# A change to a kernel

A Trainium2 kernel in raw Bass. Each change is traced through the code before it is run; then its result is given, and at the end why.

## The inputs

From the reference program:

~~~python
D_MODEL = 1024
BATCH = 1
SEQ = 256
DEPTH = 1
N_MIXERS = 2
EPS = 1e-5
CONV_WIDTH = 31
CONF_INNER = D_MODEL
SSM_EXPAND = 2
D_INNER = SSM_EXPAND * D_MODEL
SSM_HEAD_DIM = 64
SSM_HEADS = D_INNER // SSM_HEAD_DIM
SSM_GROUPS = 8
SSM_STATE = 128
SSM_CONV = 4
SSD_CHUNK = 128
SSM_CONV_DIM = D_INNER + 2 * SSM_GROUPS * SSM_STATE
SSM_IN_WIDTH = 2 * D_INNER + 2 * SSM_GROUPS * SSM_STATE + SSM_HEADS
N_EXPERTS = 32
TOP_K = 4
D_FF = D_MODEL
SWIGLU_LIMIT = 7.0
SWIGLU_ALPHA = 1.702
MOE_BLOCK = 256
kernel_name = 'hybrid_conformer_mamba2_moe_adaln'
~~~

The reference program's inputs, by name, type and shape:

~~~text
x: float32 [1, 256, 1024]
c: float32 [1, 1024]
ada_w: float32 [1, 1024, 6144]
ada_b: float32 [1, 6144]
mix_norm_g: float32 [1, 1024]
ffn_norm_g: float32 [1, 1024]
conf_pw1_w: float32 [1, 1024, 2048]
conf_pw1_b: float32 [1, 2048]
conf_dw_w: float32 [1, 31, 1024]
conf_dw_b: float32 [1, 1024]
conf_ln_g: float32 [1, 1024]
conf_ln_b: float32 [1, 1024]
conf_pw2_w: float32 [1, 1024, 1024]
conf_pw2_b: float32 [1, 1024]
ssm_in_w: float32 [0, 1024, 6176]
ssm_conv_w: float32 [0, 4, 4096]
ssm_conv_b: float32 [0, 4096]
ssm_dt_bias: float32 [0, 32]
ssm_a_log: float32 [0, 32]
ssm_d: float32 [0, 32]
ssm_norm_g: float32 [0, 2048]
ssm_out_w: float32 [0, 2048, 1024]
router_w: float32 [1, 1024, 32]
router_b: float32 [1, 32]
exp_w1: float32 [1, 32, 1024, 2048]
exp_b1: float32 [1, 32, 2048]
exp_w2: float32 [1, 32, 1024, 1024]
exp_b2: float32 [1, 32, 1024]
final_norm_g: float32 [1024]
~~~

## The kernel

This version passes the check below. Parts that the changes do not touch are left out, as marked.

~~~python
from contextlib import ExitStack
import concourse.bass as bass
from concourse import mybir
F32 = mybir.dt.float32
BF16 = mybir.dt.bfloat16
I32 = mybir.dt.int32
U32 = mybir.dt.uint32
ALU = mybir.AluOpType
ACT = mybir.ActivationFunctionType
AX = mybir.AxisListType
P = 128
EPS = 1e-5
# ... lines 13 to 15 left out
SMALL = 32
MIDDLE = 64
WIDE = 128
RING = 12
# ... lines 20 to 23 left out
def build_trunk(nc, x, c, ada_w, ada_b, mix_g, ffn_g, pw1_w, pw1_b, dw_w, dw_b, ln_g, ln_b,
                pw2_w, pw2_b, router_w, router_b, exp_w1, exp_b1, exp_w2, exp_b2, final_g, out):
    T, D = x.shape[1], x.shape[2]
    E = router_w.shape[2]
    F = exp_w2.shape[2]
    TAPS = dw_w.shape[1]
    PAD = TAPS - 1
    KT = D // P
    TT = T // P
    H = F // 2
    EXTRA = 8
    NCH = 12
# ... lines 36 to 43 left out
    CH_EXP = len(stream)
    assert E == 32 and T == 2 * WIDE and D == 1024 and NCH == RING and CH_EXP % RING == 0
    ctx = ExitStack()
    with ctx:
        def sb(name, shape, dt=F32):
            return ctx.enter_context(nc.sbuf_tensor(name, shape, dt))
        def sem(name):
            return ctx.enter_context(nc.semaphore(name))
        ring = sb("ring", [P, RING, 2048])
        ffn_rows = sb("ffn_rows", [P, 2, D])
        a2_row, sh2_row = ffn_rows[:, 0, :], ffn_rows[:, 1, :]
        hT = sb("hT", [P, KT, T])
        h2 = hT[:, :, :].rearrange("p k s -> p (k s)").rearrange("p (t d) -> p t d", t=TT)
# ... lines 57 to 87 left out
        act = sb("act", [P, F])
# ... lines 89 to 95 left out
        lnvar = act[:, 0:T]
        stat = onehot[:, :, :, :].rearrange("p b t c -> p (b t c)")
        modrow = [actT[:, 4 * n:4 * n + 4, :].rearrange("p q c -> p (q c)") for n in range(2)]
        ysb = sb("ysb", [P, 2, H])
        cact = sb("cact", [P, KT])
        cwide = sb("cwide", [P, KT, 32])
        ada_rows = [ysb[:, n, :] for n in range(2)]
        modcol = sb("modcol", [P, 2 * KT])
        a1 = sb("a1", [P, KT])
        ssq2 = sb("ssq2", [P, TT, 2])
        base2 = sb("base2", [P, TT])
# ... lines 107 to 113 stand in the diff
        pw2b_row = g2half[0:64, :]
        ffng_row = sb("ffng_row", [64, H])
        g2full = sb("g2full", [P, D])
        rw = sb("rw", [P, KT, E])
        rb_row = sb("rb_row", [P, E])
        ident = sb("ident", [P, P])
        mean_of = sb("mean_of", [P, P])
        ones_bf = sb("ones_bf", [P, P], BF16)
        before = sb("before", [P, P], BF16)
        iota_s = sb("iota_s", [P, P // SMALL, SMALL])
        iota_m = sb("iota_m", [P, P // MIDDLE, MIDDLE])
        iota_w = sb("iota_w", [P, WIDE])
        iota_e = sb("iota_e", [P, E])
# ... lines 127 to 129 left out
        topi = sb("topi", [P, TT, 8], U32)
# ... lines 131 to 143 left out
        extras = sb("extras", [P, 1], I32)
        slot = sb("slot", [P, TT, E + 2])
        gate = sb("gate", [P, TT, E + 2])
        bsel = sb("bsel", [3 * E, E + 2], BF16)
        extra_n = sb("extra_n", [P, 1])
        ranked = sb("ranked", [P, E])
        ranked_e = sb("ranked_e", [P, E], U32)
        key = sb("key", [P, E])
        tie = sb("tie", [P, E])
        seq = sb("seq", [P, E + 2], I32)
# ... lines 154 to 159 stand in the diff
        bias_of = sb("bias_of", [3 * E, 2, WIDE], BF16)
        ssq = sb("ssq", [P, TT])
        fin = sb("fin", [P, TT])
        frstd = sb("frstd", [P, TT])
        fgain = hT[:, 0:4, :].rearrange("p k s -> p (k s)")
        first = sb("first", [P, E])
# ... lines 166 to 172 stand in the diff
        s_rw, s_ab, s_b2, s_fng, s_out = sem("rw_in"), sem("ada_rows_in"), sem("b2_in"), sem("fng_in"), sem("out_done")
        s_rows1, s_rows2 = sem("rows_of_g1_spread"), sem("rows_of_g2_spread")
        landed = [sem(f"landed{n}") for n in range(RING)]
        used = sem("chunks_used")
        s_const, s_const_v = sem("const_ready"), sem("const_v_ready")
        p_c, p_vec, p_dw, p_x, v_vec, v_dw = (sem(n) for n in
            ("c_turned", "vec_turned", "dw_turned", "xn_turned", "vcol_ready", "dwcol_ready"))
        s_sq, s_fr0, s_diag = sem("x_squared"), sem("x_root"), sem("diagonals_ready")
        p_st, s_root, s_rstd = sem("stat_ready"), sem("root_ready"), sem("rstd_ready")
        s_cact, s_cwide = sem("cact_ready"), sem("cwide_ready")
        s_bhi, s_brest, s_bmid, s_b1s = sem("b1_high"), sem("b1_rest"), sem("b1_middle"), sem("b1_split")
        s_row, p_row, s_mod, s_h = sem("modrow_ready"), sem("modrow_turned"), sem("mod_ready"), sem("h_ready")
        s_glu, s_u, s_sv, s_sa, s_tapw, p_taps, s_pad = (sem(n) for n in
            ("glu_ready", "u_ready", "u_shifted_by_dve", "u_shifted_by_act", "tap_weights_ready", "pe_taps_done", "pads_zeroed"))
        s_conv, s_csq, s_stat, s_m2, s_var = (sem(n) for n in
            ("conv_ready", "conv_squared", "sums_ready", "mean_squared", "variance_ready"))
        s_cent, s_silu, s_eye = sem("centred"), sem("silu_ready"), sem("eye_ready")
        s_nrm = sem("ln_normed")
        p_y, s_x2, s_sq2, s_root2, s_h2 = sem("pw2_done"), sem("x2_ready"), sem("x2_squared"), sem("x2_root"), sem("h2_ready")
        s_base = sem("mean_square_of_half")
        s_sp, s_ident = sem("u_shifted_by_gpsimd"), sem("identity_ready")
        s_next, s_xtv, s_counts = sem("second_expert_known"), sem("h2T_ready_by_dve"), sem("counts_copied")
        s_gbias, p_xt, s_xt = sem("gated_bias_row"), sem("h2_turned"), sem("h2T_ready")
        p_log, s_logit, s_hi, s_rest, s_mid = sem("logits_done"), sem("logit_ready"), sem("h_hi"), sem("h_rest"), sem("h_mid")
        s_negm, s_prob, s_mask, p_pos, s_tab = sem("negmax_ready"), sem("prob_ready"), sem("mask_ready"), sem("pos_done"), sem("tables_ready")
        s_lov, s_gate, p_gT, s_gT, s_b2z = (sem(n) for n in
            ("h_lo", "gate_ready", "gate_turned", "gateT_ready", "b2_rows_zeroed"))
        dve = sem("vector_steps")
        pool_s = sem("gpsimd_steps")
        sel_ready, xg_done, xg_ready, oT_done, oT_ready = (sem(n) for n in
            ("select_ready", "gathered", "xg_ready", "onehot_turned", "onehotT_ready"))
        g_clamped, sig_ready, act_ready, aT_done, aT_ready = (sem(n) for n in
            ("g_clamped", "sigmoid_ready", "act_ready", "act_turned", "actT_ready"))
        y_ready, sc_done, acc_done, u_clamped, mid_act = (sem(n) for n in
            ("y_ready", "scattered", "accumulated", "u_clamped", "glu_product"))
        s_fin2, s_gain = sem("final_scaled_1"), sem("gain_applied")
        s_xcol, x_sel, s_seq = sem("extra_columns"), sem("extra_selected"), sem("sequence_ready")
        s_sum, s_ssq, s_fr, s_fin, s_ff = sem("sum_ready"), sem("sumsq_ready"), sem("final_root"), sem("final_scaled"), sem("final_rstd")
        block = ctx.enter_context(nc.Block())
        C0, MG, PB1, DB, LG, LB, AB, VECS = 0, 8, 16, 32, 40, 48, 56, 72
        def w_slot(n):
            return ring[:, n % RING, :]
        def chunk_in(n):
            return landed[n % RING], 16 * (n // RING + 1)
        def class_of(eng, at):
            return eng.value_load(wide[0:1, bass.ds(at, 1)], min_val=0, max_val=1)
        SIZES = [(MIDDLE, WIDE), (SMALL, MIDDLE)]
        REST = (SMALL, WIDE)
        COPIES = [(j, g) for j in range(SHIFTS) for g in range(NB)]
        DVE_COPIES, POOL_COPIES, ACT_COPIES = COPIES[0:4], COPIES[4:10], COPIES[10:16]
        TOPS = E // 2 - 1
        THIRD = TOPS // 3
# ... lines 225 to 236 left out
        def _(sp):
            sp.dma_start(acc[:, :, :], x[0].rearrange("(t p) d -> p t d", p=P)).then_inc(s_x, 16)
            pw1_v = pw1_w[0].rearrange("(k p) (h n) -> p h k n", p=P, h=2)
            for n, (what, k) in enumerate(stream):
                if n >= RING:
                    sp.wait_ge(used, n - RING + 1)
                dst = w_slot(n)
                if what == "ada":
                    src = ada_w[0, (k % KT) * P:(k % KT + 1) * P, k // KT * 2048:(k // KT + 1) * 2048]
                elif what == "pw1":
                    dst = dst.rearrange("p (h k n) -> p h k n", h=2, k=KT)
                    src = pw1_v[:, :, :, k * P:(k + 1) * P]
                else:
                    dst = dst.rearrange("p (a n) -> p a n", a=2)
                    two = slice(2 * k * P, (2 * k + 2) * P)
                    rows = {"pw2": pw2_w[0, two, :], "sc2": ada_w[0, two, 4 * D:5 * D],
                            "g2": ada_w[0, two, 5 * D:6 * D]}[what]
                    src = rows.rearrange("(a p) n -> p a n", p=P)
                sp.dma_start(dst, src).then_inc(landed[n % RING], 16)
                if n == KT - 1:
                    sp.wait_ge(s_pad, 1)
                    for q in range(PE_STEPS):
                        for h in range(2):
                            sp.dma_start(dwrow[16 * q:16 * q + 16, h, :, :],
                                         dw_w[0, SHIFTS * q:SHIFTS * q + SHIFTS, h * 512:(h + 1) * 512].rearrange(
                                             "j (g c) -> g j c", c=BLK)).then_inc(s_dw, 16)
                    sp.dma_start(dwlate, dw_w[0, PE_STEPS * SHIFTS:TAPS, :]).then_inc(s_dw, 16)
                if n == RING - 1:
                    sp.dma_start(rw[:, :, :], router_w[0].rearrange("(k p) e -> p k e", p=P)).then_inc(s_rw, 16)
                    sp.dma_start(rb_row[:, :], router_b[0].partition_broadcast(P)).then_inc(s_rw, 16)
                    sp.dma_start(b1f, exp_b1[0]).then_inc(s_b1, 16)
                    for g in range(2):
                        for j in range(4):
                            at = 2 * D + j * H if g == 0 else 5 * D + j * H if j < 2 else 4 * D + (j - 2) * H
                            sp.dma_start(ada_rows[g][32 * j:32 * j + 32, :],
                                         ada_b[0, at:at + H].partition_broadcast(32)).then_inc(s_ab, 16)
                    for j in range(2):
                        sp.dma_start(ffng_row[32 * j:32 * j + 32, :],
                                     ffn_g[0, j * H:(j + 1) * H].partition_broadcast(32)).then_inc(s_ab, 16)
                        sp.dma_start(pw2b_row[32 * j:32 * j + 32, :],
                                     pw2_b[0, j * H:(j + 1) * H].partition_broadcast(32)).then_inc(s_ab, 16)
                    sp.wait_ge(s_b2z, 1)
                    for r in range(2):
# ... lines 280 to 290 stand in the diff
                        src = w2_rows[bass.ds(e, 1), q - KT, :, :].rearrange("e p n -> (e p) n")
                    sp.dma_start(dst, src).then_inc(landed[q], 16)
# ... lines 293 to 299 stand in the diff
                expert(i, e)
            more = sp.value_load(extras[0:1, 0:1], min_val=0, max_val=EXTRA)
            with sp.If(more > 0):
                with sp.Fori(0, more) as i:
                    e = sp.value_load(eidx[0:1, bass.ds(i, 1)], min_val=0, max_val=E - 1)
                    expert(i + E, e)
            for t in range(TT):
                sp.wait_ge(s_fin if t == 0 else s_fin2, 1)
                sp.dma_start(out[0, t * P:(t + 1) * P, :], acc[:, t, :]).then_inc(s_out, 16)
            sp.wait_ge(s_out, 16 * TT)
        @block.gpsimd
        def _(pool):
            n = [0]
            def step(ins):
                n[0] += 1
                ins.then_inc(pool_s, 1)
            step(pool.memset(ident[:, :], 0.0))
            step(pool.memset(before[:, :], 1.0))
# ... lines 318 to 326 left out
            pool.iota(iota_s[:, :, :], pattern=[[0, P // SMALL], [1, SMALL]], base=0, channel_multiplier=0,
                      allow_small_or_imprecise_dtypes=True).then_inc(s_const, 1)
            pool.iota(iota_e[:, :], pattern=[[1, E]], base=0, channel_multiplier=0,
# ... lines 330 to 339 left out
            def spread(to, row, landing):
                for j in range(2):
                    pool.partition_broadcast(to[:, j * H:(j + 1) * H], row[32 * j:32 * j + 1, :]).then_inc(landing, 1)
# ... lines 343 to 348 left out
            spread(a2_row, modrow[1][0:64, :], s_rows2)
# ... lines 350 to 352 left out
        def _(a):
            n = [0]
            def step(ins):
                n[0] += 1
                ins.then_inc(act_s, 1)
                return n[0]
# ... lines 359 to 378 left out
            a.wait_ge(used, number["ada", KT - 1] + 1)
# ... lines 380 to 394 left out
            for t in range(KT):
                a.wait_ge(used, number["pw1", t] + 1)
# ... lines 397 to 414 left out
            a.activation(b1s[0:E, :], b1f, ACT.Copy).then_inc(s_bhi, 1)
# ... lines 416 to 428 left out
            def h2T_out(t, r, b):
                a.wait_ge(p_xt, 2 * t + r + 1)
                a.wait_ge(p_log if t else s_b1s, 1)
                a.activation(h2T[:, 4 * r:4 * r + 4, :], bank[b][:, :].rearrange("p (k s) -> p k s", k=4),
                             ACT.Copy).then_inc(s_xt, 1)
            def high(t, r):
                a.wait_ge(s_h2, 2 * t + r + 1)
# ... lines 436 to 443 left out
            h2T_out(0, 1, 6)
            high(0, 0)
            high(0, 1)
            mid(0, 0)
            mid(0, 1)
            squared(1, 0)
            squared(1, 1)
            rooted(1)
            high(1, 0)
            h2T_out(1, 0, 1)
# ... lines 454 to 460 stand in the diff
                             accum_out=psum4[:, t:t + 1]).then_inc(s_prob, 1)
            def xg_out(cnt, b, m):
                a.wait_ge(xg_done, cnt)
                if m == WIDE:
                    a.activation(xg[:, b, 0:4, :], bank[4][:, :].rearrange("p (k s) -> p k s", k=4), ACT.Copy)
                    a.activation(xg[:, b, 4:8, :], bank[5][:, :].rearrange("p (k s) -> p k s", k=4),
                                 ACT.Copy).then_inc(xg_ready, 1)
                else:
                    a.activation(xg[:, b, :, 0:m], bank[4][:, 0:KT * m].rearrange("p (k s) -> p k s", k=KT),
                                 ACT.Copy).then_inc(xg_ready, 1)
            def oT_out(cnt, b):
                a.wait_ge(oT_done, cnt)
# ... lines 473 to 494 left out
                return after
            a.wait_ge(s_tab, 1)
            w0 = a.value_load(wide[0:1, 1:2], min_val=0, max_val=1)
            either(a, w0, SIZES[0], lambda m: xg_out(1, 0, m))
            a.activation(fin[:, 1:2], eps[:, :], ACT.Sigmoid)
            a.wait_ge(s_seq, 1)
            w1 = a.value_load(wide[0:1, 2:3], min_val=0, max_val=1)
            either(a, w0, SIZES[0], lambda m: sigmoids(0, m))
            either(a, w1, SIZES[1], lambda m: xg_out(2, 1, m))
            oT_out(1, 0)
# ... lines 505 to 510 stand in the diff
                for j in range(UNROLL):
                    cur = item(it, j, cur)
            more = a.value_load(extras[0:1, 0:1], min_val=0, max_val=EXTRA)
            with a.If(more > 0):
                with a.Fori(0, more) as i:
                    xw = a.value_load(xwide[0:1, bass.ds(i, 1)], min_val=0, max_val=1)
                    oT_out(i + (E + 2), 0)
                    either(a, xw, REST, lambda m: xg_out(i + (E + 2), 0, m))
                    either(a, xw, REST, lambda m: sigmoids(i * 2 + 2 * E, m))
                    either(a, xw, REST, lambda m: actT_out(i * 2 + 2 * E, m))
# ... lines 521 to 532 left out
        def _(v):
            n = [0]
            def step(ins):
                n[0] += 1
                ins.then_inc(dve, 1)
                return n[0]
            def link(ins):
                v.wait_ge(dve, step(ins))
            v.memset(dwrow, 0.0).then_inc(s_pad, 1)
            step(v.memset(ones_bf[:, :], 1.0))
            step(v.memset(mean_of[:, :], 1.0 / D))
            step(v.memset(slot[:, :, :], -1.0))
            link(v.memset(gate[:, :, :], 0.0))
            step(v.memset(bsel[:, :], 0.0))
            step(v.memset(gate[:, :, 0:1], 1.0))
            step(v.memset(wide[:, :], 0))
            step(v.memset(seq[:, 0:1], 0))
            step(v.memset(seq[:, 1:2], 1))
            step(v.memset(seq[:, E + 1:E + 2], E + 1))
# ... lines 552 to 554 left out
            v.memset(ushift, 0.0).then_inc(s_pad, 1)
            v.wait_ge(dve, n[0])
            v.wait_ge(s_const_v, 1)
            v.wait_ge(s_fr0, 1)
            link(v.reciprocal(frstd[:, :], fin[:, :]))
            v.wait_ge(s_ident, 1)
            for t in range(TT):
                v.tensor_scalar(diag[:, t, :], ident[:, :], frstd[:, t:t + 1], None, ALU.mult).then_inc(s_diag, 1)
            v.wait_ge(s_cact, 1)
            v.tensor_copy(cwide[:, :, :], cact[:, :].unsqueeze(2).to_broadcast([P, KT, 32])).then_inc(s_cwide, 1)
            v.wait_ge(s_const, 5)
# ... lines 566 to 573 stand in the diff
                v.wait_ge(s_root, k)
                v.reciprocal(rstd, root).then_inc(s_rstd, 1)
                v.wait_ge(s_rstd, k)
            def over_tiles(ap, k):
                return ap.unsqueeze(1).to_broadcast([P, k, T])
            def normed(k):
                return bank[3 + k // 2][:, (k % 2) * T:(k % 2 + 1) * T]
            v.wait_ge(v_vec, 1)
            v.wait_ge(p_row, 1)
            turned = bank[0][:, :].rearrange("p (q j r) -> p j q r", q=4, j=4)[:, :, :, 0]
            v.tensor_tensor(modcol[:, :].rearrange("p (j q) -> p j q", j=4), turned,
                            vcol[:, AB:AB + 16].rearrange("p (j q) -> p j q", j=4), ALU.add).then_inc(s_mod, 1)
            v.wait_ge(s_mod, 1)
            link(v.scalar_tensor_tensor(out=a1[:, :], in0=modcol[:, KT:2 * KT], scalar=1.0, in1=vcol[:, MG:MG + KT],
                                        op0=ALU.add, op1=ALU.mult))
            v.wait_ge(p_x, 1)
            for k in range(KT):
                v.tensor_scalar(hT[:, k, :], normed(k), a1[:, k:k + 1], modcol[:, k:k + 1],
                                ALU.mult, ALU.add).then_inc(s_h, 1)
# ... lines 593 to 599 left out
            def tap_weights(t):
# ... lines 601 to 603 left out
                v.tensor_tensor(taps_w[:, t % 2, 0:PE_STEPS, :, :],
                                wcol[:, t // 4, 0:PE_STEPS, at:at + NB].unsqueeze(3).to_broadcast([P, PE_STEPS, NB, BLK]),
                                eye[:, :].unsqueeze(1).unsqueeze(1).to_broadcast([P, PE_STEPS, NB, BLK]),
                                ALU.mult).then_inc(s_tapw, 1)
            def gated(t):
# ... lines 609 to 612 left out
                v.scalar_tensor_tensor(out=ubuf[:, t % 2, UB:UB + T], in0=bank[1 + t % 2][:, 0:T],
                                       scalar=vcol[:, PB1 + t:PB1 + t + 1], in1=glu[:, t % 2, :],
                                       op0=ALU.add, op1=ALU.mult).then_inc(s_u, 1)
# ... lines 616 to 623 left out
            def late_taps(t):
                last = [0, 0]
                for m in range(LATE):
# ... lines 627 to 630 left out
                    if m < 2:
                        first = v.tensor_scalar(late[:, side, :], seen, w, vcol[:, DB + t:DB + t + 1] if side else 0.0,
                                                ALU.mult, ALU.add)
                        last[side] = step(first)
                    else:
                        v.wait_ge(dve, last[side])
                        last[side] = step(v.scalar_tensor_tensor(out=late[:, side, :], in0=seen, scalar=w,
                                                                 in1=late[:, side, :], op0=ALU.mult, op1=ALU.add))
                v.wait_ge(dve, n[0])
                link(v.tensor_tensor(conv[:, t, :], late[:, 0, :], late[:, 1, :], ALU.add))
            def all_taps(t):
                v.wait_ge(p_taps, t + 1)
                v.tensor_tensor(conv[:, t, :], conv[:, t, :], bank[3 + t % 2][:, 0:T], ALU.add).then_inc(s_conv, 1)
            def sums(t):
# ... lines 645 to 649 left out
                else:
                    v.wait_ge(s_stat, t)
                    v.tensor_tensor(stat[:, 0:T], stat[:, 0:T], conv[:, t, :], ALU.add)
                    v.tensor_tensor(stat[:, T:2 * T], stat[:, T:2 * T], csq[:, t % 2, :], ALU.add).then_inc(s_stat, 1)
# ... lines 654 to 675 left out
            for q in range(4):
# ... lines 677 to 679 left out
                v.tensor_tensor(conv[:, 2 * q:2 * q + 2, :], conv[:, 2 * q:2 * q + 2, :],
                                over_tiles(rstd, 2), ALU.mult).then_inc(s_nrm, 1)
            v.wait_ge(s_ab, 16 * 12)
            v.wait_ge(used, number["ada", 2 * KT - 1] + 1)
            v.tensor_tensor(modrow[0], bank[6][:, :], ada_rows[0], ALU.add).then_inc(s_row, 1)
            v.wait_ge(s_row, 2)
            v.wait_ge(s_nrm, 4)
            v.tensor_tensor(gbias_row, modrow[0][0:64, :], pw2b_row, ALU.mult).then_inc(s_gbias, 1)
            v.wait_ge(used, number["sc2", 3] + 1)
            link(v.tensor_tensor(modrow[1][0:64, :], bank[7][64:128, :], ada_rows[1][64:128, :], ALU.add))
            link(v.scalar_tensor_tensor(out=modrow[1][0:64, :], in0=bank[7][0:64, :], scalar=1.0,
                                        in1=modrow[1][0:64, :], op0=ALU.add, op1=ALU.add))
            v.tensor_tensor(modrow[1][0:64, :], modrow[1][0:64, :], ffng_row[:, :], ALU.mult).then_inc(s_row, 1)
            v.wait_ge(s_bhi, 1)
            v.tensor_tensor(b1r, b1f, b1s[0:E, :], ALU.subtract).then_inc(s_brest, 1)
            v.wait_ge(s_rows1, 6)
            for t in range(TT):
                step(v.tensor_tensor(acc[:, t, :], acc[:, t, :], xb_row, ALU.add))
            v.wait_ge(s_brest, 1)
            v.wait_ge(s_bmid, 2)
            v.tensor_tensor(b1s[2 * E:3 * E, :], b1r, b1m, ALU.subtract).then_inc(s_b1s, 1)
            v.wait_ge(s_rows2, 2)
            v.wait_ge(dve, n[0])
            def half(r):
                return slice(r * H, (r + 1) * H)
            def gated_y(t, r):
                return step(v.tensor_tensor(h2[:, t, half(r)], bank[1 + 2 * t + r][:, :], g1_row[:, half(r)], ALU.mult))
            def residual(t, r, done):
                v.wait_ge(dve, done)
                v.tensor_tensor(acc[:, t, half(r)], acc[:, t, half(r)], h2[:, t, half(r)], ALU.add).then_inc(s_x2, 1)
            def scaled(t, r):
                v.wait_ge(s_x2, 2 * t + r + 1)
                step(v.tensor_tensor(h2[:, t, half(r)], acc[:, t, half(r)], a2_row[:, half(r)], ALU.mult))
            def base(t):
                v.wait_ge(s_sq2, 2 * t + 1)
                v.tensor_scalar(base2[:, t:t + 1], ssq2[:, t, 0:1], 1.0 / D, EPS, ALU.mult, ALU.add).then_inc(s_base, 1)
            def normed2(t):
                v.wait_ge(s_root2, t + 1)
                link(v.reciprocal(rstd2[:, t:t + 1], root2[:, t:t + 1]))
            def modulated(t, r):
                v.scalar_tensor_tensor(out=h2[:, t, half(r)], in0=h2[:, t, half(r)], scalar=rstd2[:, t:t + 1],
                                       in1=sh2_row[:, half(r)], op0=ALU.mult, op1=ALU.add).then_inc(s_h2, 1)
# ... lines 722 to 726 left out
            def low(t, r):
                v.wait_ge(s_mid, 2 * t + r + 1)
                v.tensor_tensor(hsplit[:, 2, t, half(r)], h2[:, t, half(r)], hsplit[:, 1, t, half(r)],
                                ALU.subtract).then_inc(s_lov, 1)
            def logits(t):
                v.wait_ge(p_log, t + 1)
                v.tensor_tensor(logit[:, t, :], bank[7][:, t * E:(t + 1) * E], rb_row[:, :], ALU.add).then_inc(s_logit, 1)
                v.wait_ge(s_logit, t + 1)
            def choose(t):
                link(v.max(top[:, t, :], logit[:, t, :]))
                v.tensor_scalar(negm[:, t:t + 1], top[:, t, 0:1], -1.0, None, ALU.mult).then_inc(s_negm, 1)
                link(v.max_index(topi[:, t, :], top[:, t, :], logit[:, t, :]))
                link(v.tensor_copy(topf[:, t, :], topi[:, t, 0:TOP_K]))
                link(v.tensor_tensor(hits[:, t, :, :], iota_e[:, :].unsqueeze(1).to_broadcast([P, TOP_K, E]),
                                     topf[:, t, :].unsqueeze(2).to_broadcast([P, TOP_K, E]), ALU.is_equal))
                link(v.tensor_reduce(mask[:, t, :], hits[:, t, :, :].rearrange("p k e -> p e k"), AX.X, ALU.add))
# ... lines 743 to 764 left out
            step(v.memset(gate4, 0.0))
            v.wait_ge(used, number["pw2", 3] + 1)
# ... lines 767 to 782 left out
            v.tensor_scalar(wide[:, 1:2], counts[:, 0:1], float(MIDDLE), None, ALU.is_gt).then_inc(s_tab, 1)
            link(v.scalar_tensor_tensor(out=slot[:, :, 1:E + 1], in0=bank[0][:, 0:TT * E].rearrange("p (t e) -> p t e", t=TT),
                                        scalar=1.0, in1=mask[:, :, :], op0=ALU.add, op1=ALU.mult))
            link(v.tensor_scalar(slot[:, :, 1:E + 1], slot[:, :, 1:E + 1], -1.0, None, ALU.add))
            v.wait_ge(s_tab, 1)
            def select(e, b, m):
                iota = {SMALL: iota_s[:, :, :].rearrange("p a s -> p (a s)"), WIDE: iota_w[:, :],
                        MIDDLE: iota_m[:, :, :].rearrange("p a s -> p (a s)")}[m]
                for t in range(TT):
                    v.tensor_scalar(onehot[:, b, t, :], iota, slot[:, t, bass.ds(e, 1)], None,
                                    ALU.is_equal).then_inc(sel_ready, 1)
                    v.tensor_scalar(onehot_bf[:, b, t, 0:m], iota[:, 0:m], slot[:, t, bass.ds(e, 1)], None,
                                    ALU.is_equal).then_inc(sel_ready, 1)
                v.tensor_copy(bias_of[:, b, 0:m], bsel[:, bass.ds(e, 1)].to_broadcast([3 * E, m])
                              ).then_inc(sel_ready, 1)
            for t in range(TT):
                v.tensor_scalar(onehot_bf[:, 0, t, :], iota_w[:, :], slot[:, t, 1:2], None, ALU.is_equal
                                ).then_inc(sel_ready, 1)
# ... lines 801 to 806 stand in the diff
            def rank(r):
                at = slice(8 * r, 8 * r + 8)
                link(v.max(ranked[:, at], key[:, :]))
                link(v.max_index(ranked_e[:, at], ranked[:, at], key[:, :]))
                if r < E // 8 - 1:
# ... lines 812 to 818 stand in the diff
            v.tensor_tensor(g2_sum, bank[3][64:128, :], g2_sum, ALU.add).then_inc(s_row, 1)
            step(v.tensor_scalar(over[:, :], cnt[:, :], float(WIDE), None, ALU.is_gt))
            step(v.tensor_scalar(over2[:, :], cnt[:, :], float(WIDE + SMALL), None, ALU.is_gt))
            rank(2)
            rank(3)
# ... lines 824 to 833 stand in the diff
            for t in range(TT):
                step(v.tensor_scalar(gatek[:, t, :], prob[:, t, :], rp4[:, t:t + 1], None, ALU.mult))
            v.wait_ge(dve, n[0])
            for t in range(TT):
                step(v.tensor_tensor(gates4[:, t, :, :], hits[:, t, :, :],
                                     gatek[:, t, :].unsqueeze(2).to_broadcast([P, TOP_K, E]), ALU.mult))
            v.wait_ge(dve, n[0])
            link(v.tensor_reduce(gate[:, :, 1:E + 1], gates4[:, :, :, :].rearrange("p t k e -> p t e k"), AX.X,
                                 ALU.add))
            for t in range(TT):
                v.tensor_copy(gate4[:, t, bass.ds(0, 2, 2), :], gate[:, t, 1:E + 1].unsqueeze(1).to_broadcast([P, 2, E])
# ... lines 845 to 852 left out
            for r in range(2):
                step(v.tensor_copy(g2half[64 * r:64 * r + 64, :], g2full[64 * r:64 * r + 64, r * H:(r + 1) * H]))
            v.wait_ge(s_b2, 32)
            v.wait_ge(dve, n[0])
            v.tensor_tensor(b2f[:, :], b2f[:, :], g2half[:, :], ALU.mult).then_inc(y_ready, 1)
            def accumulate(i2, at, t):
                v.wait_ge(sc_done, i2 + t + 1)
                for r in range(2):
                    ins = v.scalar_tensor_tensor(out=acc[:, t, r * H:(r + 1) * H], in0=S_PS[t][r][:, :],
                                                 scalar=gate[:, t, bass.ds(at, 1)],
                                                 in1=acc[:, t, r * H:(r + 1) * H], op0=ALU.mult, op1=ALU.add)
                ins.then_inc(acc_done, 1)
            def activations(i2, m):
# ... lines 866 to 871 left out
                for h in range(2):
                    v.wait_ge(u_clamped, i2 + (h + 1))
                    v.wait_ge(g_clamped, i2 + (h + 1))
                    v.scalar_tensor_tensor(out=u_lim[h][:, 0:c], in0=u_lim[h][:, 0:c], scalar=1.0,
                                           in1=g_lim[h][:, 0:c], op0=ALU.add, op1=ALU.mult).then_inc(mid_act, 1)
                for h in range(2):
                    v.wait_ge(mid_act, i2 + (h + 1))
                    v.wait_ge(sig_ready, i2 + (h + 1))
                    v.tensor_tensor(act[:, h * c:(h + 1) * c], act[:, h * c:(h + 1) * c], u_lim[h][:, 0:c],
                                    ALU.mult).then_inc(act_ready, 1)
            def y_out(m):
                if m == WIDE:
                    v.tensor_tensor(ysb[:, 0, :], bank[2][:, :], g2full[:, 0:H], ALU.mult)
                    v.tensor_tensor(ysb[:, 1, :], bank[3][:, :], g2full[:, H:], ALU.mult).then_inc(y_ready, 1)
                else:
                    v.tensor_tensor(ysb[:, 0, :], bank[2][:, :], g2half[:, :], ALU.mult).then_inc(y_ready, 1)
            def expert_at(at):
                return v.value_load(seq[0:1, bass.ds(at, 1)], min_val=0, max_val=E + 1)
            def item(it, j, cur, e_prev, e_cur):
                i2 = it * (2 * UNROLL) + 2 * j
                ch = it * (UNROLL * NCH) + (CH_EXP + NCH * j)
                def select_next(m):
                    v.wait_ge(used, ch - 4)
# ... lines 895 to 903 left out
                def middle(m):
                    v.wait_ge(used, ch + KT)
                    activations(i2, m)
                    v.wait_ge(used, ch + NCH)
# ... lines 908 to 910 left out
            def prepare_extra(e):
                step(v.tensor_scalar(slot[:, :, E + 1:E + 2], slot[:, :, bass.ds(e + 1, 1)], float(-WIDE), None, ALU.add))
# ... lines 913 to 916 left out
            e1 = v.value_load(seq[0:1, 2:3], min_val=0, max_val=E + 1)
            either(v, w1, SIZES[1], lambda m: select(e1, 1, m))
            def middle_0(m):
                v.wait_ge(used, CH_EXP + KT)
                activations(0, m)
                v.wait_ge(used, CH_EXP + NCH)
                y_out(m)
            link(v.tensor_reduce(extra_n[:, :], over[:, :], AX.X, ALU.add))
            v.tensor_copy(extras[:, :], extra_n[:, :]).then_inc(s_seq, 1)
            v.tensor_copy(negm[:, 0:1], eps[:, :]).then_inc(acc_done, 1)
            link(v.tensor_scalar(first[:, :], iota_e[:, :], -1.0, float(E), ALU.mult, ALU.add))
            link(v.scalar_tensor_tensor(out=first[:, :], in0=over2[:, :], scalar=2.0 * E, in1=first[:, :],
                                        op0=ALU.mult, op1=ALU.add))
            link(v.tensor_tensor(first[:, :], first[:, :], over[:, :], ALU.mult))
            link(v.max(order[:, :], first[:, :]))
            link(v.tensor_scalar(orderw[:, :], order[:, :], 2.0 * E, None, ALU.is_gt))
            v.tensor_copy(xwide[:, :], orderw[0:1, :]).then_inc(s_seq, 1)
            link(v.scalar_tensor_tensor(out=order[:, :], in0=orderw[:, :], scalar=-2.0 * E, in1=order[:, :],
                                        op0=ALU.mult, op1=ALU.add))
            v.tensor_scalar(eidx[:, :], order[0:1, :], -1.0, float(E), ALU.mult, ALU.add).then_inc(s_seq, 1)
# ... lines 937 to 942 left out
            item(0, 1, w1, 1, e1)
# ... lines 944 to 952 left out
            with v.If(more > 0):
                with v.Fori(0, more) as i:
# ... lines 955 to 959 left out
                    def up_done(m):
                        v.wait_ge(used, i * NCH + (CH_EXP + E * NCH + KT))
                        activations(i * 2 + 2 * E, m)
                    def down_done(m):
                        v.wait_ge(used, i * NCH + (CH_EXP + E * NCH + NCH))
# ... lines 965 to 978 left out
            v.wait_ge(s_fng, 16)
            v.tensor_tensor(fgain, acc[:, 0, :], fng, ALU.mult).then_inc(s_gain, 1)
# ... lines 981 to 984 left out
            v.scalar_tensor_tensor(out=acc[:, 1, :], in0=acc[:, 1, :], scalar=frstd[:, 1:2], in1=fng,
                                   op0=ALU.mult, op1=ALU.mult).then_inc(s_fin2, 1)
        @block.tensor
        def _(pe):
# ... lines 989 to 992 left out
            def ada(kk):
# ... lines 994 to 996 left out
                for j in range(4):
                    ins = mm(bank[7 - g % 2][32 * j:32 * j + 32, :], cwide[:, k, :], w_slot(n)[:, 512 * j:512 * j + 512],
                             start=(k == 0), stop=(k == KT - 1))
                ins.then_inc(used, 1)
# ... lines 1001 to 1036 left out
            for t in range(KT):
                n = number["pw1", t]
                pe.wait_ge(*chunk_in(n))
                w = w_slot(n).rearrange("p (h k n) -> p h k n", h=2, k=KT)
# ... lines 1041 to 1044 left out
                for h in range(2):
                    for k in range(KT):
                        if t == 0 and h == 0:
                            pe.wait_ge(s_h, k + 1)
                        ins = mm(bank[1 + t % 2][:, h * T:(h + 1) * T], w[:, h, k, :], hT[:, k, :],
                                 start=(k == 0), stop=(k == KT - 1))
                ins.then_inc(used, 1)
# ... lines 1052 to 1064 left out
            def half_rows(what, q, b):
                n = number[what, q]
                pe.wait_ge(*chunk_in(n))
                for j in range(4):
                    ins = mm(bank[b][32 * j:32 * j + 32, :], cwide[:, 2 * q + j // 2, :], w_slot(n)[:, H * j:H * j + H],
                             start=(q == 0), stop=(q == 3))
                ins.then_inc(used, 1)
            for q in range(4):
                half_rows("sc2", q, 7)
            def pw2(t, r, k):
                w = w_slot(number["pw2", k // 2]).rearrange("p (a n) -> p a n", a=2)
                return mm(bank[1 + 2 * t + r][:, :], conv[:, k, t * P:(t + 1) * P], w[:, k % 2, r * H:(r + 1) * H],
                          start=(k == 0), stop=(k == KT - 1))
            def turn_h2(t, r, b):
                pe.wait_ge(s_h2, 2 * t + r + 1)
# ... lines 1080 to 1101 left out
            for k in range(KT):
# ... lines 1103 to 1106 left out
                if k % 2:
                    ins.then_inc(used, 1)
# ... lines 1109 to 1135 left out
            def first_gather(m):
                per = 512 // m
                for k in range(KT):
                    if k == KT // 2:
                        pe.wait_ge(s_lov, 2 * TT)
                    for part in range(3):
                        for t in range(TT):
                            ins = mm(bank[4 + k // per][:, k % per * m:(k % per + 1) * m],
                                     hsplit[:, part, t, k * P:(k + 1) * P], onehot_bf[:, 0, t, 0:m],
                                     start=(part == 0 and t == 0), stop=(part == 2 and t == TT - 1))
                ins.then_inc(xg_done, 1)
            def scatter(b, m):
                for t in range(TT):
                    for r in range(2):
                        if m == WIDE:
                            ins = mm(S_PS[t][r][:, :], onehotT[:, b, t, :], ysb[:, r, :], start=True, stop=True)
                        else:
                            ins = mm(S_PS[t][r][:, :], onehotT[64 * r:64 * r + 64, b, t, :],
                                     ysb[64 * r:64 * r + 64, 0, :], start=True, stop=True)
                    ins.then_inc(sc_done, 1)
            def arrived(i, q):
                pe.wait_ge(landed[q], i * 16 + 16 * (CH_EXP // RING + 1))
                return w_slot(q)
            def up_bias(b, m):
                for n in range(2):
# ... lines 1161 to 1169 stand in the diff
                            ins = mm(up_to(m, n, r), xg[:, b, k, 0:m], wk[:, at:at + span(m)],
                                     start=False, stop=(k == KT - 1))
                    ins.then_inc(used, 1)
            def down(i, i2, m):
                q = KT * m // WIDE // 2
                for h in range(2):
                    pe.wait_ge(act_ready, i2 + (h + 1))
                    for n in range(q):
                        ins = tr(bank[5 - h][:, n * P:(n + 1) * P], act[:, bass.ds((h * q + n - n % 2) * P + n % 2, P, 2) if q > 1 else slice(h * P, h * P + P)],
                                 ident[:, :])
                    ins.then_inc(aT_done, 1)
                pe.wait_ge(aT_ready, i2 + 1)
                for f in range(KT):
                    if f == q:
                        pe.wait_ge(aT_ready, i2 + 2)
                    wk = arrived(i, KT + f // 2) if f % 2 == 0 else wk
                    at = f // (2 * q) * m
                    sides = 2 if m == SMALL else 1
                    row = m * (f % sides)
                    for r in range(2):
                        dst = bank[2 + r][:, :] if m == WIDE else bank[2][64 * r + row:64 * r + row + m, :]
                        ins = mm(dst, actT[:, f % (2 * q), at:at + m], wk[:, f % 2 * D + r * H:f % 2 * D + (r + 1) * H],
                                 start=(f < sides), stop=(f >= KT - sides))
                    if f % 2:
                        ins.then_inc(used, 1)
            def class_at(at):
                return pe.value_load(wide[0:1, bass.ds(at, 1)], min_val=0, max_val=1)
            def item(it, j, prev, cur):
                i, i2, b = it * UNROLL, it * (2 * UNROLL) + 2 * j, j
                i = i + j
                def first(m):
# ... lines 1201 to 1204 left out
                    up(i, b, m, range(2))
# ... lines 1206 to 1213 left out
                either(pe, cur, SIZES[j], lambda m: up(i, b, m, range(2, KT)))
# ... lines 1215 to 1220 left out
                return after
            pe.wait_ge(s_tab, 1)
            w0 = pe.value_load(wide[0:1, 1:2], min_val=0, max_val=1)
            pe.wait_ge(sel_ready, 2)
            pe.wait_ge(s_lov, TT + 1)
            either(pe, w0, SIZES[0], first_gather)
            def item_0():
                def begin(m):
                    if m == WIDE:
                        pe.wait_ge(s_row, 4)
                    pe.wait_ge(sel_ready, 3)
                    up_bias(0, m)
                    pe.wait_ge(xg_ready, 1)
                    up(0, 0, m, range(KT))
                pe.wait_ge(s_counts, 1)
                either(pe, w0, SIZES[0], begin)
                pe.wait_ge(s_seq, 1)
                after = class_at(2)
                pe.wait_ge(sel_ready, 10)
                either(pe, after, SIZES[1], lambda m: gather(1, m))
                turn_onehot(0)
                pe.wait_ge(s_gate, TT)
                for t in range(TT):
                    ins = tr(bank[7][:, t * P:(t + 1) * P], gate4[:, t, :, :].rearrange("p r e -> p (r e)"), ident[:, :])
                ins.then_inc(p_gT, 1)
                pe.wait_ge(oT_ready, 1)
                turn_onehot(1)
                pe.wait_ge(xg_ready, 2)
                either(pe, w0, SIZES[0], lambda m: down(0, 0, m))
                return after
# ... lines 1251 to 1257 stand in the diff
                pe.wait_ge(s_gT, 1)
                pe.wait_ge(acc_done, 1)
                for t in range(TT):
                    for r in range(2):
                        ins = mm(S_PS[t][r][:, :], gateT[64 * r:64 * r + 64, t, :], b2f[64 * r:64 * r + 64, :],
                                 start=True, stop=True)
                    ins.then_inc(sc_done, 1)
                either(pe, cur, SIZES[1], lambda m: up(1, 1, m, range(2, 5)))
                pe.wait_ge(y_ready, 2)
                pe.wait_ge(acc_done, 3)
                either(pe, w0, SIZES[0], lambda m: scatter(0, m))
                either(pe, cur, SIZES[1], lambda m: up(1, 1, m, range(5, KT)))
# ... lines 1270 to 1288 left out
            with pe.If(more > 0):
                with pe.Fori(0, more) as i:
# ... lines 1291 to 1297 left out
                    def all_up(m):
                        up_bias(0, m)
                        up(i + E, 0, m, range(KT))
# ... lines 1301 to 1322 left out
~~~

## The check

Each version is built for the chip and then run in the instruction-level simulator with its race detector on. The run must end, and the outputs must be finite and agree with the reference within bounds. A version can fail by a data race, a semaphore race, a deadlock, NaN or inf, wrong values, a read of memory that it has not written, or a refusal by the build. The simulator fills memory that was never written with NaN and refuses most reads of bytes that still belong to an earlier tile.

## Change 1, to the kernel above

~~~diff
--- before.py
+++ after.py
@@ -107,7 +107,8 @@
         root2 = sb("root2", [P, TT])
         rstd2 = sb("rstd2", [P, TT])
         b1s = sb("b1s", [3 * E, 2 * F], BF16)
-        b1f = sb("b1f", [E, 2 * F])[:, :]
+        side_0 = sb("side_0", [P, 2048])
+        b1f = side_0[0:E, :]
         b1r, b1m = flat[0:E, :], b1f.bitcast(BF16)[:, 0:2 * F]
         b2f = sb("b2f", [P, H])
         g2half = sb("g2half", [P, H])
@@ -154,6 +155,9 @@
         nexte = sb("nexte", [1, E], I32)
         second_e = sb("second_e", [1, 1], I32)
         cnt = sb("cnt", [P, E])
+        untie = sb("untie", [P, E])
+        fewest, few8 = sb("fewest", [P, E]), sb("few8", [P, 8])
+        few8_e = sb("few8_e", [P, 8], U32)
         xwide = sb("xwide", [1, EXTRA], I32)
         over2 = sb("over2", [P, E])
         onehot_bf = sb("onehot_bf", [P, 2, TT, WIDE], BF16)
@@ -166,7 +170,8 @@
         order = sb("order", [P, EXTRA])
         orderw = sb("orderw", [P, EXTRA])
         eidx = sb("eidx", [1, EXTRA], I32)
-        fng = a2_row
+        fng = hT[:, 4:8, :].rearrange("p k s -> p (k s)")
+        sides = [side_0[:, :], ffn_rows[:, :, :].rearrange("p a n -> p (a n)")]
         bank = [ctx.enter_context(nc.psum_tensor(f"bank{n}", [P, 512], F32)) for n in range(8)]
         S_PS = [bank[6:8], bank[4:6]]
         s_x, s_c, s_vec, s_dw, s_b1 = sem("x_in"), sem("c_in"), sem("vec_in"), sem("dw_in"), sem("b1_in")
@@ -280,11 +285,12 @@
                         sp.dma_start(b2f[64 * r:64 * r + E, :], exp_b2[0, :, r * H:(r + 1) * H]).then_inc(s_b2, 16)
             w1_rows = exp_w1[0].rearrange("e (k p) n -> e k p n", p=P)
             w2_rows = exp_w2[0].rearrange("e (q p a) n -> e q p (a n)", p=P, a=2)
-            def expert(i, e):
+            def expert(i, e, apart=()):
                 for q in range(NCH):
-                    sp.wait_ge(used, i * NCH + (CH_EXP + q - RING + 1))
+                    if q >= len(apart):
+                        sp.wait_ge(used, i * NCH + (CH_EXP + q - RING + 1))
                     if q < KT:
-                        dst = w_slot(q)
+                        dst = apart[q] if q < len(apart) else w_slot(q)
                         src = w1_rows[bass.ds(e, 1), q, :, :].rearrange("e p n -> (e p) n")
                     else:
                         dst = w_slot(q)
@@ -293,7 +299,9 @@
             expert(0, 0)
             sp.wait_ge(s_next, 1)
             e1 = sp.value_load(second_e[0:1, 0:1], min_val=0, max_val=E - 1)
-            expert(1, e1)
+            sp.wait_ge(s_b1s, 1)
+            sp.wait_ge(s_h2, 4)
+            expert(1, e1, sides)
             sp.wait_ge(s_seq, 4)
             with sp.Fori(2, E) as i:
                 e = sp.value_load(nexte[0:1, bass.ds(i, 1)], min_val=0, max_val=E - 1)
@@ -454,7 +462,6 @@
             high(1, 1)
             mid(1, 0)
             mid(1, 1)
-            a.dma_start(fng, final_g.partition_broadcast(P)).then_inc(s_fng, 16)
             a.wait_ge(s_negm, TT)
             for t in range(TT):
                 a.activation(prob[:, t, :], top[:, t, 0:TOP_K], ACT.Exp, bias=negm[:, t:t + 1],
@@ -505,6 +512,8 @@
             oT_out(2, 1)
             either(a, w0, SIZES[0], lambda m: actT_out(0, m))
             item(0, 1, w1)
+            a.wait_ge(s_lov, 2 * TT)
+            a.dma_start(fng, final_g.partition_broadcast(P)).then_inc(s_fng, 16)
             a.wait_ge(s_seq, 4)
             with a.Fori(1, E // UNROLL) as it:
                 cur = class_of(a, it * UNROLL + 1)
@@ -566,8 +575,10 @@
             for b in range(3):
                 step(v.tensor_copy(bsel[E * b:E * b + E, 1:E + 1], ident[0:E, 0:E]))
             step(v.tensor_scalar(tie[:, :], iota_e[:, :], -1.0, float(E - 1), ALU.mult, ALU.add))
+            step(v.tensor_scalar(untie[:, :], iota_e[:, :], 1.0, -float(E - 1), ALU.mult, ALU.add))
             v.wait_ge(dve, n[0])
             step(v.memset(tie[:, 0:1], -float(E * E * E)))
+            step(v.memset(untie[:, 0:1], -float(E * E * E)))
             v.tensor_reduce(eye[:, :], ident[:, :].rearrange("p (j c) -> p c j", j=SHIFTS), AX.X, ALU.add
                             ).then_inc(s_eye, 1)
             def rstd_out(k):
@@ -801,6 +812,12 @@
             v.tensor_copy(bias_of[:, 0, :], bsel[:, 1:2].to_broadcast([3 * E, WIDE])).then_inc(sel_ready, 1)
             v.tensor_copy(cnt[:, :], counts).then_inc(s_counts, 1)
             v.wait_ge(s_counts, 1)
+            step(v.scalar_tensor_tensor(out=fewest[:, :], in0=cnt[:, :], scalar=-float(E), in1=untie[:, :],
+                                        op0=ALU.mult, op1=ALU.add))
+            v.wait_ge(dve, n[0])
+            link(v.max(few8[:, :], fewest[:, :]))
+            link(v.max_index(few8_e[:, :], few8[:, :], fewest[:, :]))
+            v.tensor_copy(second_e[0:1, :], few8_e[0:1, 0:1]).then_inc(s_next, 1)
             low(1, 1)
             link(v.scalar_tensor_tensor(out=key[:, :], in0=cnt[:, :], scalar=float(E), in1=tie[:, :],
                                         op0=ALU.mult, op1=ALU.add))
@@ -812,7 +829,6 @@
                     link(v.match_replace(key[:, :], ranked[:, at], key[:, :], -float(E * E * E * E)))
             rank(0)
             rank(1)
-            v.tensor_copy(second_e[0:1, :], ranked_e[0:1, TOPS:TOPS + 1]).then_inc(s_next, 1)
             g2_sum = modrow[1][64:128, :]
             v.wait_ge(used, CH_EXP)
             link(v.tensor_tensor(g2_sum, bank[3][0:64, :], ada_rows[1][0:64, :], ALU.add))
@@ -824,10 +840,11 @@
             for where, ranks, most_rows in ((slice(3, E + 1, 6), slice(THIRD, 2 * THIRD), MIDDLE),
                                             (slice(5, E + 1, 6), slice(0, THIRD), MIDDLE),
                                             (slice(7, E + 1, 6), slice(2 * THIRD, TOPS), MIDDLE),
-                                            (slice(2, E + 1, 2), slice(TOPS, E - 1), SMALL)):
+                                            (slice(4, E + 1, 2), slice(TOPS, E - 2), SMALL),
+                                            (slice(2, 3), slice(E - 2, E - 1), SMALL)):
                 step(v.tensor_scalar(wide[:, where], ranked[:, ranks], E * (most_rows + 1) - 0.5, None, ALU.is_gt))
                 step(v.tensor_scalar(seq[:, where], ranked_e[:, ranks], 1.0, None, ALU.add))
-                step(v.tensor_copy(nexte[0:1, slice(where.start - 1, E, where.step)], ranked_e[0:1, ranks]))
+                step(v.tensor_copy(nexte[0:1, slice(where.start - 1, where.stop - 1, where.step)], ranked_e[0:1, ranks]))
             v.tensor_copy(most[:, :], eps[:, :]).then_inc(s_seq, 1)
             v.wait_ge(s_prob, TT)
             link(v.reciprocal(rp4[:, :], psum4[:, :]))
@@ -1161,9 +1178,11 @@
                     for r in range(parts(m)):
                         at = n * F + r * span(m)
                         mm(up_to(m, n, r), bias_of[:, b, 0:m], b1s[:, at:at + span(m)], start=True, stop=False)
-            def up(i, b, m, ks):
+            def up(i, b, m, ks, apart=False):
                 for k in ks:
                     wk = arrived(i, k)
+                    if apart and k < len(sides):
+                        wk = sides[k]
                     for n in range(2):
                         for r in range(parts(m)):
                             at = n * F + r * span(m)
@@ -1251,7 +1270,7 @@
             def item_1(cur):
                 def begin(m):
                     up_bias(1, m)
-                    up(1, 1, m, range(2))
+                    up(1, 1, m, range(2), True)
                 either(pe, cur, SIZES[1], begin)
                 after = class_at(3)
                 pe.wait_ge(oT_ready, 2)
~~~

### Trace

1. The hunks, in order.
   - `b1f` becomes `side_0[0:E, :]` of a [128, 2048] buffer.
   - New tiles are `untie`, `fewest`, `few8`, `few8_e`.
   - `fng` moves from `a2_row` to `hT[:, 4:8, :]`. `sides` names `side_0` and all of `ffn_rows`.
   - SP: `expert` takes `apart`. Expert 1 sends chunks 0 and 1 to `sides` with no `used` wait, after `s_b1s` and `s_h2`.
   - ACT: the `fng` DMA moves behind `item(0, 1, w1)` and a wait on `s_lov`.
   - DVE: `untie` is built, `second_e` comes from `few8_e`, and the slices for `wide`, `seq` and `nexte` are regrouped.
   - PE: `up` gains `apart`, and `item_1` reads `sides` for k = 0, 1.

2. Space. `b1f` was 2F = 2048 fp32, 8192 bytes per partition, and `side_0` is also 8192. The new tiles add 128 + 128 + 32 + 32 = 320 bytes. The whole total cannot be formed because many declarations are left out, and the growth is small.

3. Does the new choice name the expert that the ranking puts in its place? `untie` is e − 31, with column 0 at −32768. `fewest` = −32·cnt + e − 31. Its maximum is the smallest count, with ties to the largest e. `key` = 32·cnt + 31 − e, with column 0 lowered by 32768. Positions 0..30 of `ranked` are therefore experts 1..31, and position 30 is the smallest count with the largest e. Within one count all 32 values differ, so keys are unique. Expert 0 stays last even at cnt = 256, where its key is still negative. Hence `few8_e[0]` equals `ranked_e[30]`, and every value is exact in fp32.

4. Slices. `slice(4, 33, 2)` gives columns 4, 6, ..., 32, which is 15, against ranks 15..29, also 15. `slice(2, 3)` takes rank 30. The first `nexte` slice is 3, 5, ..., 31, again 15 columns, and the second is column 1. For the three step-6 groups, stop − 1 is 32 = E, as before. `seq[2]` is rank 30 plus 1, which agrees with `second_e`. All 31 positions are covered once. The low ranks keep the SMALL threshold, with MIDDLE as their larger class.

5. DVE hazards and operands. `untie` is filled, `v.wait_ge(dve, n[0])` follows, and only then is column 0 set. That memset is a counted step with many waits on `dve` behind it. `cnt` is covered by `v.wait_ge(s_counts, 1)`. `fewest` is waited for by `v.wait_ge(dve, n[0])`, while `max` and `max_index` are both linked before the copy to `second_e`. The output shapes are [P, 8] with U32 indices, the same form as `topi`. SP reads `second_e` behind `s_next`. Nothing is stale here.

6. Can expert 1's chunk 0 overwrite the bias source in `side_0`? The last printed use is `v.tensor_tensor(b1s[2 * E:3 * E, :], b1r, b1m, ALU.subtract).then_inc(s_b1s, 1)`, after `s_bhi`, `s_brest` and `s_bmid`. The middle ACT split is left out but counted by `s_bmid` 2. `sp.wait_ge(s_b1s, 1)` closes the overlap. For `ffn_rows`, `scaled` reads `a2_row` and `modulated` reads `sh2_row`. The fourth `s_h2` comes from the last `modulated`, so `sp.wait_ge(s_h2, 4)` covers both printed readers.

7. Is `hT[:, 4:8, :]` free for `fng`? Four k of 256 columns are h2 for t = 1. `low(1, 1)` is its last DVE reader and brings `s_lov` to 4. That `low` waits for `s_mid`, which follows ACT's high and mid passes. PE turns of h2 precede `p_log` 2, which DVE waits for before `s_negm`, and ACT has waited for `s_negm`. `fgain` is `hT[:, 0:4, :]`, disjoint. The final reader waits for `s_fng`. Moving the DMA cannot block, because `s_lov` does not depend on ACT's item 1.

8. Matching of reads and writes for `sides`. In `item_1`, k = 0 and 1 still call `arrived(1, k)` and then take `wk = sides[k]`, for either class. The remaining calls cover k = 2 up to KT in ring slots. Nothing is sent to `sides` again, since the loop from 2 calls `expert(i, e)` with an empty `apart`. At i = 2, q = 0, SP waits for `used` ≥ CH_EXP + 24 − 11 = CH_EXP + 13, which is safe. Expert 1's q = 2 waits for CH_EXP + 3, so slot 2 has been consumed.

9. What do the skipped waits release besides ring slots? They also spaced out increments of `landed[0]` and `landed[1]`. Put B = 16·(CH_EXP // 12). Stream chunks bring `landed[0]` to B. Expert 0 chunk 0 raises it to B + 16, and PE's `arrived(0, 0)` waits for B + 16. Expert 1 chunk 0 adds another 16 on the same semaphore, for `arrived(1, 0)` at B + 32.
   Formerly expert 1, q = 0 required `used` ≥ CH_EXP + 12 − 11 = CH_EXP + 1. PE makes that increment only after `arrived(0, 0)` has passed. The first DMA had therefore landed, and its wait was over, before the second was issued.

10. Does another printed wait replace that order? Before the expert 1 DMA, SP has issued all of expert 0. Its q = 11 waits for `used` ≥ CH_EXP + 11 − 11 = CH_EXP, which says only that the stream chunks were consumed. `s_next` comes from DVE counts, `s_b1s` from the bias split and `s_h2` from normalization. None of these waits for expert 0's `landed[0]`. PE reaches `up(0, 0, m, range(KT))` after `pe.wait_ge(s_counts, 1)`, and DVE continues independently from those counts to `s_next`. So SP may issue expert 1 chunk 0 while PE has not passed `arrived(0, 0)` and the first DMA has no observed completion.

11. Issue order on SP does not supply completion order. The Trainium skill's page "DMA: Bandwidth & Descriptors" says completion is not FIFO per issuing engine, and warns about exactly two in-flight DMAs sharing a semaphore: later increments can fill an earlier threshold. Here the second DMA's increments can take `landed[0]` from B towards B + 16, and PE would then read `w_slot(0)` too soon. The same holds for `landed[1]`. On a usual schedule expert 0's chunk was issued much earlier and probably lands first, so values may well be right. The ambiguity of the wait remains.

12. Can the skipped waits cause a hang? No: each removed wait only made SP later, and the totals B + 16 and B + 32 are still reached. Later waits at B + 48 and upward also agree.

13. Weighing. Ranking, slices, buffer reuse and the moved gain load all hold on the printed lines. The standing fault is `landed[0]` and `landed[1]`: PE's expert 0 wait can be met by expert 1's increments, with no wait ordering the two DMAs. Wrong weights from the ring slot would be its consequence and depend on timing. The forecast is a semaphore race, with doubt only over whether the detector orders completions of one queue.

Verdict before the run: it fails with a semaphore race (chance of passing: 36 in 100).

### Result

The version failed with a semaphore race.

~~~text
SemaphoreRace: PE (I-3404) waits for semaphore $112 landed0 >= 64, which can be met by SP (I-144) (incremented it to 64) and also by SP (I-183) (incremented it to 80): on hardware the wait may pass after either.
~~~

## Trying a fix

Step 9 found it: with `CH_EXP` 36, B is 48; PE's wait for 64 on `landed0` is `arrived(0, 0)`, I-144 is expert 0's chunk, I-183 expert 1's. The second increment must follow the first; `landed[1]` needs the same order. A wait in `expert` covers both.

~~~diff
--- before.py
+++ after.py
@@ -288,5 +288,7 @@
             def expert(i, e, apart=()):
                 for q in range(NCH):
-                    if q >= len(apart):
+                    if q < len(apart):
+                        sp.wait_ge(*chunk_in(CH_EXP + q))
+                    else:
                         sp.wait_ge(used, i * NCH + (CH_EXP + q - RING + 1))
                     if q < KT:
~~~

SP now waits for 64 on `landed[0]` and `landed[1]` before each side DMA, so its increment to 80 follows those that PE's wait counts. Both awaited DMAs are already issued, so no deadlock arises; totals and space stay unchanged. PE need not finish with either chunk first. The remaining risk is a second fault behind this one, chiefly a left-out reader of `ffn_rows` or `hT`; the printed readers are covered. Chance of passing: 86 in 100.

The patched version passed the check.

The pass confirms that SP's wait for expert 0's landings orders the increments on `landed0`; no run shows the wait on `landed[1]` by itself, and the patched version was not run on a chip. The patch cures the fault and keeps both side buffers. It gives up having expert 0's and expert 1's chunk q in flight together, for q = 0 and 1.

## Why change 1 failed

An increment that a wait did not count is safe when it is ordered after that wait, or after the increments that the wait counted. The message supplies the first half of the case: either increment can meet the wait. The skill's DMA page supplies the reason: completion is not FIFO per issuing engine. Before the change, `used` >= CH_EXP + 1 gave the first kind of order; the patched version gives the second.

A chip can be harmed: by the DMA page, 16 engines finish independently, so early increments of the second DMA can fill the count while part of `w_slot(0)` is stale. How often this happens was not measured.

The trace in hindsight. The forecast of a semaphore race was right. Steps 9 to 11 decided it and hold: the dropped `used` wait was recognised as the order between two increments of one semaphore, and no other wait replaced it. Step 3 has one slip: `v.memset(tie[:, 0:1], -float(E * E * E))` sets column 0 of `tie` to −32768, so the key of expert 0 is 32·cnt − 32768 and not the formula's value lowered by 32768; its conclusion that expert 0 stays last holds. The result settles step 13's doubt whether the detector orders completions of one queue: it did not accept issue order on SP here. Step 6 relied partly on the left-out ACT split, and step 7 on left-out PE and ACT lines. The failing message does not test them; the patched version passes with those placements kept. The matching fault on `landed[1]` in step 11 is not named by the message; the patched version covers it by the same wait at q = 1.

To carry over. When a DMA gets its own buffer and its slot-free wait is dropped, check whether that wait also kept its semaphore increment behind the consumer's wait for the previous DMA. If so, and no other wait gives an order, issue the next DMA on that semaphore only after the consumer's wait has passed or after the previous DMA's full landing, or use a separate semaphore and recount the later cumulative thresholds.
